# A change to a kernel

A Trainium2 kernel in raw Bass for eight cores. Each change is traced through the code before it is run; then its result is given, and at the end why.

## The inputs

From the reference program:

~~~python
D_MODEL = 1024
BATCH = 8
SEQ = 4096
DEPTH = 1
HEAD_DIM = 64
MIX_WIDTH = D_MODEL
ATTN_WIDTH = MIX_WIDTH // 2
SGU_WIDTH = MIX_WIDTH - ATTN_WIDTH
N_Q_HEADS = ATTN_WIDTH // HEAD_DIM
N_KV_HEADS = 2
Q_PER_KV = N_Q_HEADS // N_KV_HEADS
KV_WIDTH = N_KV_HEADS * HEAD_DIM
N_SGU_HEADS = 8
SGU_HEAD_DIM = SGU_WIDTH // N_SGU_HEADS
WINDOW = 128
BLOCK = 128
CHUNK = 128
NORM_EPS = 1e-5
NEG_INF = -1e30
SPLIT_SIZES = (ATTN_WIDTH, KV_WIDTH, KV_WIDTH, ATTN_WIDTH, SGU_WIDTH, SGU_WIDTH, SGU_WIDTH)
IN_WIDTH = sum(SPLIT_SIZES)
kernel_name = "hybrid_swa_sink_gmlp_parallel_heads"
def setup_inputs(seed: int = 0) -> dict:
    key = jax.random.key(seed)
    ks = jax.random.split(key, 12)
    f32 = jnp.float32
    x = jax.random.normal(ks[0], (BATCH, SEQ, D_MODEL), f32)
    norm_g = 1.0 + 0.02 * jax.random.normal(ks[1], (DEPTH, D_MODEL), f32)
    w_in = jax.random.normal(ks[2], (DEPTH, D_MODEL, IN_WIDTH), f32) * D_MODEL ** -0.5
    b_in = 0.02 * jax.random.normal(ks[3], (DEPTH, IN_WIDTH), f32)
    attn_sinks = 0.5 * jax.random.normal(ks[4], (DEPTH, N_Q_HEADS), f32)
    sgu_ln_g = 1.0 + 0.02 * jax.random.normal(ks[5], (DEPTH, SGU_WIDTH), f32)
    sgu_ln_b = 0.02 * jax.random.normal(ks[6], (DEPTH, SGU_WIDTH), f32)
    sgu_w = jax.random.normal(ks[7], (DEPTH, N_SGU_HEADS, CHUNK, CHUNK), f32) * CHUNK ** -0.5
    sgu_b = 1.0 + 0.02 * jax.random.normal(ks[8], (DEPTH, N_SGU_HEADS, CHUNK), f32)
    w_out = jax.random.normal(ks[9], (DEPTH, MIX_WIDTH, D_MODEL), f32) * MIX_WIDTH ** -0.5
    b_out = 0.02 * jax.random.normal(ks[10], (DEPTH, D_MODEL), f32)
    final_norm_g = 1.0 + 0.02 * jax.random.normal(ks[11], (D_MODEL,), f32)
    return {"x": x, "norm_g": norm_g, "w_in": w_in, "b_in": b_in,
            "attn_sinks": attn_sinks, "sgu_ln_g": sgu_ln_g, "sgu_ln_b": sgu_ln_b,
            "sgu_w": sgu_w, "sgu_b": sgu_b, "w_out": w_out, "b_out": b_out,
            "final_norm_g": final_norm_g}
~~~

## The kernel

This version passes the check below. Parts that the changes do not touch are left out, as marked.

~~~python
from contextlib import ExitStack
import numpy as np
import ml_dtypes
import concourse.bass as bass
import concourse.mybir as mybir
from concourse.bass_utils import run_bass_kernel_spmd
F32 = mybir.dt.float32
BF16 = mybir.dt.bfloat16
AF = mybir.ActivationFunctionType
ALU = mybir.AluOpType
D = 1024
T = 4096
NCORES = 8
NT = T // 128
NS = T // 512
INW = 2816
EPS = 1e-5
NCB = 22
CB_Q, CB_K, CB_V, CB_U, CB_VS, CB_ZS, CB_ZA = 0, 4, 5, 6, 10, 14, 18
FM = [0, 1, 2, 3, 4, 6, 7, 8, 9, 14, 15, 16, 17, 18, 19, 20, 21]
PA_G, PA_BIAS, PA_ID, PA_W = 0, 8, 25, 89
PB_SINK, PB_LNB, PB_LNG, PB_BV, PB_MZ, PB_MT, PB_MC, PB_W = 0, 4, 8, 12, 140, 204, 236, 300
PH_GELU, PH_SILU, PH_EXP = 0, 1, 2
PH_FUNC = (AF.Gelu, AF.Silu, AF.Exp)
LAT = 0.10
LAT_PE = 0.18
LAT_DMA = 1.6
DMA_US_PER_KB = 1.024 / 310.0
TABLE_US = 1.5
MODE_US = 0.10
class Bank:
    def __init__(self, cls, size=1):
        self.cls, self.size = cls, size
        self.at = None
        self.users = []
        self.left = 0
class Op:
    __slots__ = ("alts", "deps", "alloc", "uses", "prio", "phase", "gate", "mode", "dsem", "kb", "n", "left", "outs",
                 "eng", "fn", "fin", "index", "dval", "nready", "final", "after", "port")
    def __init__(self):
        self.outs = []
        self.fin = None
        self.final = False
class Graph:
    def __init__(self):
        self.ops = []
        self.lw = {}
        self.rd = {}
    def op(self, eng, fn, reads=(), writes=(), cost=0.1, prio=0.0, alloc=(), uses=(), phase=None, gate=None, mode=None,
           dsem=None, kb=0, final=False, after=(), port=False):
        o = Op()
        o.port = port
        o.alts = eng if isinstance(eng, dict) else {eng: (cost, fn)}
        deps = {}
        for k in reads:
            if k in self.lw:
                deps[id(self.lw[k])] = self.lw[k]
        for k in writes:
            if k in self.lw:
                deps[id(self.lw[k])] = self.lw[k]
            for r in self.rd.get(k, ()):
                deps[id(r)] = r
        for b in uses:
            w = b.users[0]
            deps[id(w)] = w
        o.deps = list(deps.values())
        o.after = tuple(after)
        o.alloc, o.uses = tuple(alloc), tuple(uses)
        for b in o.alloc:
            b.users.append(o)
        for b in o.uses:
            b.users.append(o)
        o.prio, o.phase, o.gate, o.mode, o.dsem, o.kb = prio, phase, gate, mode, dsem, kb
        o.n = len(self.ops)
        o.final = final
        for k in reads:
            self.rd.setdefault(k, []).append(o)
        for k in writes:
            self.lw[k] = o
            self.rd[k] = []
        self.ops.append(o)
        return o
class Scheduler:
    ENGS = ("pe", "act", "dve", "pool", "sp")
    CAPS = {"S": 4, "V": 2, "P": 4}
    PLACES = {"S": (0,), "V": (4, 6), "P": (6, 7, 5, 4)}
    def __init__(self, graph, warm, warmed):
        self.g, self.warm, self.warmed = graph, warm, warmed
    def run(self):
# ... lines 90 to 96 left out
        free = {e: 0.0 for e in self.ENGS}
# ... lines 98 to 109 left out
        dma_free = [0.0]
        mode = [None]
        port = [0.0]
        def now_ready(o):
            t = 0.0
            for d in o.deps:
                e = d.eng
                lat = 0.0 if (e == "pe" and "pe" in o.alts) else LAT_PE if e == "pe" else LAT
                t = max(t, d.fin + lat)
            o.nready = t
            for e in o.alts:
                avail[e].append(o)
        def pick_banks(o):
            t, got, taken = 0.0, [], set()
            for b in o.alloc:
                if used[b.cls] + b.size + sum(x.size for x, _ in got if x.cls == b.cls) > self.CAPS[b.cls]:
                    return None
                best = None
                for pref, i in enumerate(self.PLACES[b.cls]):
                    cells = range(i, i + b.size)
                    if any(bank_owner[c] is not None or c in taken for c in cells):
                        continue
                    ti = max(bank_t[c] for c in cells)
                    key = (max(ti, free["pe"]), pref)
                    if best is None or key < best[0]:
                        best = (key, i, ti)
                if best is None:
                    return None
                got.append((b, best[1]))
                taken.update(range(best[1], best[1] + b.size))
                t = max(t, best[2])
            return t, got
# ... lines 142 to 145 left out
        while done < len(ops):
            best = None
            cp = phases[cur[0]] if cur[0] < len(phases) else 1 << 30
            for e in self.ENGS:
                eb = None
                for o in avail[e]:
                    if o.phase is not None and o.phase > cp:
                        continue
                    if o.gate is not None and o.gate > cp:
                        nxt = phases[cur[0] + 1] if cur[0] + 1 < len(phases) else None
                        if not (o.gate == nxt and phase_left[cp] <= 1):
                            continue
                    banks = None
                    est = max(free[e], o.nready)
                    if o.alloc:
                        r = pick_banks(o)
                        if r is None:
                            continue
                        est, banks = max(est, r[0]), r[1]
                    if e == "pool" and o.dsem is None and o.alts[e][0] > 0.3 or e == "dve" and o.port:
                        est = max(est, port[0])
                    if len(o.alts) > 1:
                        mine = est + o.alts[e][0]
                        if any(max(free[x], o.nready) + c < mine - 1e-9 for x, (c, _) in o.alts.items() if x != e):
                            continue
                    key = (est, o.prio, o.n)
                    if eb is None or key[0] < eb[0][0] - 0.02 or (key[0] < eb[0][0] + 0.02 and key[1:] < eb[0][1:]):
                        eb = (key, o, e, banks)
                if eb is not None and (best is None or eb[0][0] < best[0][0]):
                    best = eb
            if best is None:
                raise RuntimeError("scheduler stuck at %d of %d" % (done, len(ops)))
            (est, _, _), o, e, banks = best
            cost, fn = o.alts[e]
            for x in o.alts:
                avail[x].remove(o)
            if e == "pe":
                if mode[0] != o.mode:
                    cost += MODE_US
                mode[0] = o.mode
            o.eng, o.fn = e, fn
            free[e] = est + cost
            if e == "pool" and o.dsem is None and cost > 0.3 or e == "dve" and o.port:
                port[0] = est + cost
            if o.dsem is not None:
                start = max(dma_free[0], est + cost + 0.5)
                dma_free[0] = start + o.kb * DMA_US_PER_KB
                o.fin = dma_free[0] + LAT_DMA
            else:
                o.fin = est + cost
            order[e].append(o)
            if banks:
                for b, i in banks:
                    b.at = i
                    used[b.cls] += b.size
# ... lines 201 to 231 left out
def emit(nc, order, eng_sem):
# ... lines 233 to 245 left out
        items = []
# ... lines 247 to 263 left out
    for e in merged:
        for o in merged[e]:
            if o.final:
                finals[id(o.dsem)] = (o.dsem, max(o.dval, finals.get(id(o.dsem), (None, 0))[1]))
    def run(engine, items):
        for fn, waits, inc in items:
            for sem, val in waits:
                engine.wait_ge(sem, val)
            fn(engine).then_inc(inc[0], inc[1])
    def sync(e):
        run(e, progs["sp"])
        for sem, val in finals.values():
            e.wait_ge(sem, val)
# ... lines 277 to 282 left out
def build_program():
    nc = bass.Bass("TRN2", target_bir_lowering=False)
    def din(name, shape, dt=F32):
        return nc.dram_tensor(name, list(shape), dt, kind="ExternalInput").ap()
    x_d = din("x", [T, D])
# ... lines 288 to 296 left out
    out_d = nc.dram_tensor("out", [T, D], F32, kind="ExternalOutput").ap()
    with ExitStack() as es:
        def sb(name, shape, dt):
            return es.enter_context(nc.sbuf_tensor(name, list(shape), dt))
        def sem(name):
            return es.enter_context(nc.semaphore(name))
        w_fm = sb("w_fm", [128, 17, 8, 128], BF16)
        w_vs = sb("w_vs", [128, 8, 512], BF16)
        w_v = sb("w_v", [128, 8, 128], BF16)
        w_out = sb("w_out_bf", [128, 8, D], BF16)
        xa = sb("xa", [128, 4, D], F32)
        xe = sb("xe", [128, 4, D], F32)
        xn = sb("xn", [128, 4, D], BF16)
        xT = sb("xT", [128, 2, 8, 512], BF16)
        qT = sb("qT", [128, 2, 4, 512], BF16)
        kT = sb("kT", [128, 12, 128], BF16)
        v_r = sb("v_r", [128, 12, 128], BF16)
        zaT = sb("zaT", [128, 4, 512], BF16)
        uT = sb("uT", [128, 4, 512], BF16)
        zsT = sb("zsT", [128, 4, 512], BF16)
        vs_f = sb("vs_f", [128, 3, 512], F32)
        vln = sb("vln", [128, 4, 512], BF16)
        PT = sb("PT", [128, 2, 2, 768], BF16)
        msk = sb("msk", [128, 2, 768], BF16)
        LR = sb("LR", [128, 2, 512], F32)
        mixT = sb("mixT", [128, 2, 8, 512], BF16)
        sgt = sb("sgt", [128, 2, 512], F32)
        junk = sb("junk", [128, D], BF16)
        ones64 = sb("ones64", [128, 64], BF16)
        esink = sb("esink", [128, 4], F32)
        bvs = sb("bvs_sb", [128, 512], F32)
        WT = sb("WT_bf", [128, 8, 128], BF16)
        Cmat = sb("Cmat", [128, 4, 128], F32)
        pa = sb("pack_a_sb", [128, PA_W], F32)
        pb = sb("pack_b_sb", [128, PB_W], F32)
# ... lines 332 to 335 left out
        mz, mt, mc = (pb[:, a:b].bitcast(BF16) for a, b in ((PB_MZ, PB_MT), (PB_MT, PB_MC), (PB_MC, PB_W)))
        bout = sb("bout_sb", [128, D], F32)
        gf = sb("gf_sb", [128, D], F32)
        nh = sb("neghalf", [128, 4], F32)
        dmy = sb("dmy", [128, 2], F32)
        st_ss = sb("st_ss", [128, 2, 4], F32)
        st_ms = sb("st_ms", [128, 2, 4], F32)
        st_rs = sb("st_rs", [128, 2, 4], F32)
        st_bn = sb("st_bn", [128, 3, 6], F32)
        st_mv = sb("st_mv", [128, 3, 2], F32)
        st_ve = sb("st_ve", [128, 3], F32)
        st_lr = sb("st_lr", [128, 3], F32)
        st_fs = sb("st_fs", [128, 4], F32)
        st_fm = sb("st_fm", [128, 4], F32)
        st_fr = sb("st_fr", [128, 4], F32)
        pp = es.enter_context(nc.psum_tensor("pp", [128, 8, 512], F32))
        def bank(h):
            return pp[:, h.at, :]
        def banks(h):
            return pp[:, h.at:h.at + h.size, :]
        eng_sem = {e: sem("s_" + e) for e in ("pe", "act", "dve", "pool")}
        d_xa = [sem(f"d_xa{i}") for i in range(4)]
        d_xe = [sem(f"d_xe{i}") for i in range(4)]
        d_st = [sem(f"d_st{i}") for i in range(4)]
        d_wo = [sem(f"d_wo{i}") for i in range(8)]
        d_ac = [sem(f"d_ac{i}") for i in range(4)]
        d_tr = [sem(f"d_tr{i}") for i in range(4)]
        G = Graph()
        d_once = []
        def load_const(key, dst, src, eng="act", kb=64, prio=0.0, after=()):
            s = sem(f"d_c{len(d_once)}")
            d_once.append(s)
            G.op(eng, lambda e: e.dma_start(out=dst, in_=src), writes=[key] if isinstance(key, str) else key, cost=0.5,
                 dsem=s, kb=kb, prio=prio, after=after)
        def warm(func):
            return lambda e: e.activation(out=dmy[:, 1:2], in_=dmy[:, 0:1], func=func)
        def load_xa(st, tt):
            after = [w_op[13 + 2 * tt]] if st == 1 else ()
            G.op("sp", lambda e: e.dma_start(out=xa[:, tt, :], in_=x_d[(4 * st + tt) * 128:(4 * st + tt + 1) * 128, :]),
                 writes=[("xa", tt)], cost=0.5, dsem=d_xa[tt], kb=512, prio=st - 1.5 + 0.01 * tt, after=after)
        for tt in range(4):
# ... lines 377 to 390 left out
            o = G.op("sp", lambda e: e.dma_start(out=stage, in_=win_d[cb]), writes=key, cost=0.5, dsem=s, kb=512,
                     prio=-1.4 + 0.01 * cb, after=[w_op[cb - 1]] if cb else ())
# ... lines 393 to 403 left out
        def square_x(st, tt):
            par = st % 2
            G.op("act", lambda e: e.activation(out=junk[:], in_=xa[:, tt, :], func=AF.Square, accum_out=st_ss[:, par, tt:tt + 1]),
                 reads=[("xa", tt)], writes=["junk", ("ss", par, tt)], cost=1.25, prio=(st - 1.0 if st > 1 else -2.0) + 0.01 * tt + 0.05)
        def rstd_x(st, tts):
            par = st % 2
            a, b = tts[0], tts[-1] + 1
            G.op("pool", lambda e: e.tensor_scalar(out=st_ms[:, par, a:b], in0=st_ss[:, par, a:b], scalar1=1.0 / D, scalar2=EPS,
                                                   op0=ALU.mult, op1=ALU.add),
                 reads=[("ss", par, t) for t in tts], writes=[("ms", par, t) for t in tts], cost=0.19, prio=st - 1.0 if st > 1 else -2.0)
            G.op("pool", lambda e: e.tensor_tensor(out=st_rs[:, par, a:b], in0=st_ms[:, par, a:b], in1=nh[:, 0:b - a], op=ALU.pow),
                 reads=[("ms", par, t) for t in tts] + ["nh"], writes=[("rs", par, t) for t in tts], cost=0.57, prio=st - 1.0 if st > 1 else -2.0)
        def scale_x(st, tt):
            par = st % 2
            fa = lambda e: e.activation(out=xn[:, tt % 4, :], in_=xa[:, tt, :], func=AF.Copy, scale=st_rs[:, par, tt:tt + 1])
            fd = lambda e: e.tensor_scalar(out=xn[:, tt % 4, :], in0=xa[:, tt, :], scalar1=st_rs[:, par, tt:tt + 1], scalar2=None,
                                           op0=ALU.mult)
            G.op({"act": (1.16, fa), "dve": (0.75, fd)}, None, reads=[("xa", tt), ("rs", par, tt)], writes=[("xn", tt % 4)],
                 prio=(st - 0.9 if st > 1 else -2.0) + 0.01 * tt, port=True)
            if st + 1 < NS:
                load_xa(st + 1, tt)
        def transpose_x(st, tt):
            xb = st % 2
            if st > 1:
                G.op("sp", lambda e: e.dma_start_transpose(out=xT[:, xb, :, tt * 128:(tt + 1) * 128], in_=xn[:, tt % 4, :]),
                     reads=[("xn", tt % 4)], writes=[("xT", xb, tt)], cost=0.5, dsem=d_tr[tt], kb=400, prio=st - 0.8 + 0.04 * tt)
                return
            h = Bank("P")
            def tr(e):
                pt = bank(h).bitcast(BF16).rearrange("p (c t) -> p c t", c=8)
                for c in range(8):
                    ins = e.transpose(pt[:, c, :], xn[:, tt % 4, c * 128:(c + 1) * 128], ident)
                return ins
            G.op("pe", tr, reads=[("xn", tt % 4), "c_ident"], cost=0.47, alloc=[h], prio=st - 0.8 + 0.04 * tt, mode="full")
            out = xT[:, xb, :, tt * 128:(tt + 1) * 128]
            def ps(h=h):
                return bank(h).bitcast(BF16).rearrange("p (c t) -> p c t", c=8)
            G.op({"dve": (0.68, lambda e: e.tensor_copy(out=out, in_=ps())), "act": (1.06, lambda e: e.activation(out=out, in_=ps(), func=AF.Copy))},
                 None, uses=[h], writes=[("xT", xb, tt)], prio=st - 0.79 + 0.04 * tt)
        def fm_group(st, cb, dst, key, func, prio):
            h = Bank("P")
            xb = st % 2
            def mm(e):
                for k in range(8):
                    ins = e.matmul(bank(h), lhsT=w_fm[:, FM.index(cb), k, :], rhs=xT[:, xb, k, :], start=(k == 0), stop=(k == 7))
                return ins
# ... lines 450 to 467 left out
            def mmv(e):
                for tt in range(4):
                    for k in range(8):
                        ins = e.matmul(bank(h)[:, tt * 128:(tt + 1) * 128], lhsT=xT[:, xb, k, tt * 128:(tt + 1) * 128],
                                       rhs=w_v[:, k, :], start=(k == 0), stop=(k == 7))
                return ins
            G.op("pe", mmv, reads=[("xT", xb, t) for t in range(4)] + [("w", CB_V)], cost=1.79, alloc=[h], prio=v0 + 0.3, mode="full")
            def vsrc(lo, a, b):
                return bank(h).rearrange("p (a c) -> p a c", a=4)[lo:lo + 64, a:b, :]
            def vop(lo, a, b, slot):
                G.op("dve", lambda e: e.tensor_tensor(out=v_r[lo:lo + 64, slot:slot + b - a, :], in0=vsrc(lo, a, b),
                                                      in1=bv_bc[lo:lo + 64].unsqueeze(1).to_broadcast([64, b - a, 128]), op=ALU.add),
                     uses=[h], reads=["c_bv"], writes=[("v", lo, slot + i) for i in range(b - a)], cost=0.15 + 0.134 * (b - a), prio=v0 + 0.3)
# ... lines 481 to 486 left out
        def vs_first(hs):
            for c in range(4):
                def mmvs(e, c=c):
                    for tt in range(4):
                        for k in range(8):
                            ins = e.matmul(bank(hs[tt])[:, c * 128:(c + 1) * 128], lhsT=xT[:, 0, k, tt * 128:(tt + 1) * 128],
                                           rhs=w_vs[:, k, c * 128:(c + 1) * 128], start=(k == 0), stop=(k == 7))
                    return ins
                G.op("pe", mmvs, reads=[("xT", 0, t) for t in range(4)] + [("w", CB_VS + c)],
                     writes=[("vs0", t) for t in range(4)], cost=1.8, alloc=hs if c == 0 else (),
                     uses=() if c == 0 else hs, prio=-0.38 + 0.02 * c, mode="full")
        def vs_tile(st, tt, h=None):
            xb, vb = st % 2, (4 * st + tt) % 3
            v0 = st - 0.38 + 0.02 * tt
            if h is None:
                h = Bank("P")
                def mmvs(e):
                    for k in range(8):
                        ins = e.matmul(bank(h), lhsT=xT[:, xb, k, tt * 128:(tt + 1) * 128], rhs=w_vs[:, k, :], start=(k == 0),
                                       stop=(k == 7))
                    return ins
                G.op("pe", mmvs, reads=[("xT", xb, tt)] + [("w", CB_VS + c) for c in range(4)], cost=1.73,
                     alloc=[h], prio=v0, mode="full")
            G.op("dve", lambda e: e.tensor_tensor(out=vs_f[:, vb, :], in0=bank(h), in1=bvs[:], op=ALU.add), uses=[h],
                 reads=([("vs0", tt)] if st == 0 else []) + ["c_bvs"], writes=[("vs_f", vb)], cost=0.68, prio=v0 - 0.3)
            G.op("act", lambda e: e.activation(out=vs_f[:, vb, :], in_=vs_f[:, vb, :], func=AF.Gelu), writes=[("vs_f", vb)],
                 cost=0.6, prio=v0 - 0.3, phase=3 * st + PH_GELU)
            G.op("dve", lambda e: e.bn_stats(out=st_bn[:, vb, :], in_=vs_f[:, vb, :]), reads=[("vs_f", vb)], writes=[("bn", vb)],
                 cost=0.69, prio=v0)
            G.op("dve", lambda e: e.bn_aggr(out=st_mv[:, vb, :], in_=st_bn[:, vb, :]), reads=[("bn", vb)], writes=[("mv", vb)],
                 cost=0.18, prio=v0)
            G.op("pool", lambda e: e.tensor_scalar(out=st_ve[:, vb:vb + 1], in0=st_mv[:, vb, 1:2], scalar1=1.0, scalar2=EPS,
                                                   op0=ALU.mult, op1=ALU.add),
                 reads=[("mv", vb)], writes=[("ve", vb)], cost=0.19, prio=v0)
            G.op("pool", lambda e: e.tensor_tensor(out=st_lr[:, vb:vb + 1], in0=st_ve[:, vb:vb + 1], in1=nh[:, 0:1], op=ALU.pow),
                 reads=[("ve", vb), "nh"], writes=[("lr", vb)], cost=0.57, prio=v0)
            G.op("dve", lambda e: e.tensor_scalar(out=vln[:, tt, :], in0=vs_f[:, vb, :], scalar1=st_mv[:, vb, 0:1],
                                                  scalar2=st_lr[:, vb:vb + 1], op0=ALU.subtract, op1=ALU.mult),
                 reads=[("vs_f", vb), ("mv", vb), ("lr", vb)], writes=[("vln", tt)], cost=0.55, prio=v0 + 0.1, port=True)
        def gelu_part(st):
            for c in range(4):
                fm_group(st, CB_U + c, uT[:, c, :], ("uT", c), AF.Gelu, st - 0.46 + 0.02 * c)
            hs = [Bank("P") if st == 0 else None for _ in range(4)]
            if st == 0:
                vs_first(hs)
            for tt in range(4):
                vs_tile(st, tt, hs[tt])
        def silu_part(st):
            for c in range(4):
                fm_group(st, CB_ZS + c, zsT[:, c, :], ("zsT", c), AF.Silu, st - 0.22 + 0.02 * c)
            for c in range(4):
                fm_group(st, CB_ZA + c, zaT[:, c, :], ("zaT", c), AF.Silu, st - 0.14 + 0.02 * c)
        def mix_part(st):
            mb = st % 2
            for jj in range(4):
                h = Bank("P")
                def mmg(e, jj=jj, h=h):
                    for pc in range(4):
                        for hh in range(2):
                            hd = 2 * jj + hh
                            ins = e.matmul(bank(h)[hh * 64:(hh + 1) * 64, pc * 128:(pc + 1) * 128],
                                           lhsT=vln[:, pc, hd * 64:(hd + 1) * 64], rhs=WT[:, hd, :], start=True, stop=True)
                    return ins
                v0 = st - 0.12 + 0.01 * jj
                G.op("pe", mmg, reads=[("vln", pc) for pc in range(4)] + ["WT"], cost=0.45, alloc=[h], prio=v0 - 5, mode="col")
                sb_ = jj % 2
                G.op("pool", lambda e, jj=jj: e.tensor_tensor(out=uT[:, jj, :], in0=uT[:, jj, :], in1=zsT[:, jj, :], op=ALU.mult),
                     reads=[("uT", jj), ("zsT", jj)], writes=[("uT", jj)], cost=1.27, prio=v0)
                G.op("dve", lambda e, jj=jj, h=h, sb_=sb_: e.scalar_tensor_tensor(
                    out=sgt[:, sb_, :].rearrange("p (c t) -> p c t", c=4), in0=bank(h).rearrange("p (c t) -> p c t", c=4),
                    scalar=lng[:, jj:jj + 1], in1=Cmat[:, jj, :].unsqueeze(1).to_broadcast([128, 4, 128]), op0=ALU.mult, op1=ALU.add),
                    uses=[h], reads=["c_lng", ("Cmat", jj)], writes=[("sgt", sb_)], cost=0.745, prio=v0 - 0.5)
                fn = lambda e, jj=jj, sb_=sb_: e.tensor_tensor(out=mixT[:, mb, 4 + jj, :], in0=sgt[:, sb_, :], in1=uT[:, jj, :], op=ALU.mult)
                G.op({"dve": (0.70, fn), "pool": (1.16, fn)}, None, reads=[("sgt", sb_), ("uT", jj)],
                     writes=[("mixS", mb, jj), ("mst", 2 * mb), ("mst", 2 * mb + 1)], prio=v0, port=True)
        def attention(st, j):
            n = 4 * st + j
            qb, mb = st % 2, st % 2
            ph = 3 * st + PH_EXP
            v0 = st + 0.1 * j
            p2 = n % 2
            first = n == 0
            s0, s1, s2 = ((n - 1) % 12, n % 12, (n + 1) % 12)
            S = Bank("S", 4)
            def mms(e):
                sv = banks(S)
                for q0, cs in ((0, (0, 3)), (1, (3, 4))):
                    for g in range(2):
                        gs = slice(g * 64, (g + 1) * 64)
                        for r, slot in ((0, s1), (1, s0)):
                            if first and r == 1:
                                continue
                            ins = e.matmul(sv[r * 64:(r + 1) * 64, 2 * g + q0, 0:128 * (cs[1] - cs[0])], lhsT=kT[gs, slot, r * 64:(r + 1) * 64],
# ... lines 580 to 593 left out
                def ex(e):
                    e.activation(out=PT[0:64, p2, :, 0:384], in_=banks(S)[0:64, 0::2, 0:384], func=AF.Exp, scale=0.125)
                    e.activation(out=PT[0:64, p2, :, 384:512], in_=banks(S)[0:64, 1::2, 0:128], func=AF.Exp, scale=0.125)
                    return e.activation(out=PT[64:128, p2, :, 512:768], in_=banks(S)[64:128, 1::2, 128:384], func=AF.Exp, scale=0.125)
                def mk(e):
                    e.tensor_tensor(out=PT[0:64, p2, :, 0:512], in0=PT[0:64, p2, :, 0:512], in1=msk[0:64, :, 0:512], op=ALU.mult)
                    return e.tensor_tensor(out=PT[64:128, p2, :, 512:768], in0=PT[64:128, p2, :, 512:768], in1=msk[64:128, :, 512:768], op=ALU.mult)
            else:
                def ex(e):
                    return e.activation(out=PT[:, p2, :, :].rearrange("p g (b c) -> p (g b) c", b=2), in_=banks(S)[:, :, 0:384], func=AF.Exp, scale=0.125)
                def mk(e):
                    return e.tensor_tensor(out=PT[:, p2, :, :], in0=PT[:, p2, :, :], in1=msk[:], op=ALU.mult)
            G.op("act", ex, uses=[S], writes=[("PT", p2)], cost=2.0 if first else 1.47, prio=v0 - 0.5, phase=ph)
            G.op("dve", mk, reads=["msk"], writes=[("PT", p2)], cost=0.96, prio=v0 - 0.5, port=True)
            V = Bank("V", 2)
            def mmpv(e):
# ... lines 610 to 627 left out
                return ins
            vkeys = [("v", 0, s1), ("v", 64, s2), ("v", 64, s1)] + ([] if first else [("v", 0, s0)])
            G.op("pe", mmpv, reads=[("PT", p2)] + vkeys + ["ones64"],
                 cost=0.80, alloc=[V], prio=v0 - 11, mode="col")
            lb = n % 2
            def lnop(e):
                for c in range(4):
                    ins = e.activation(out=LR[:, lb, c * 128:(c + 1) * 128].rearrange("p (h q) -> p h q", h=2),
                                       in_=banks(V)[:, :, 256 + c * 64:320 + c * 64], func=AF.Ln, bias=esink[:, c:c + 1])
                return ins
            G.op("act", lnop, uses=[V], reads=["esink"], writes=[("LR", lb)], cost=1.25, prio=v0 - 0.6, phase=ph)
            G.op("act", lambda e: e.activation(out=LR[:, lb, :], in_=LR[:, lb, :], func=AF.Exp, scale=-1.0), reads=[("LR", lb)],
                 writes=[("LR", lb)], cost=0.63, prio=v0 - 0.6, phase=ph)
            G.op("pool", lambda e: e.tensor_tensor(out=LR[:, lb, :].rearrange("p (c q) -> p c q", c=4),
                                                   in0=LR[:, lb, :].rearrange("p (c q) -> p c q", c=4),
                                                   in1=zaT[:, :, j * 128:(j + 1) * 128], op=ALU.mult),
                 reads=[("LR", lb)] + [("zaT", c) for c in range(4)], writes=[("LR", lb)], cost=1.15, prio=v0 - 0.5)
            G.op("dve", lambda e: e.tensor_tensor(out=mixT[:, mb, 0:4, j * 128:(j + 1) * 128].rearrange("p c (h q) -> p c h q", h=2),
                                                  in0=banks(V)[:, :, 0:256].rearrange("p h (c q) -> p c h q", c=4),
                                                  in1=LR[:, lb, :].rearrange("p (c h q) -> p c h q", c=4, h=2), op=ALU.mult),
                 uses=[V], reads=[("LR", lb)], writes=[("mixA", mb, j), ("mst", 2 * mb), ("mst", 2 * mb + 1)], cost=0.69, prio=v0 - 0.6)
        def load_xe(n):
            s = n % 4
            st = n // 4
            G.op("sp", lambda e: e.dma_start(out=xe[:, s, :], in_=x_d[n * 128:(n + 1) * 128, :]), writes=[("xe", s, 0), ("xe", s, 1)],
                 cost=0.5, dsem=d_xe[s], kb=512, prio=st + 0.2 + 0.1 * s)
            G.op("pool", lambda e: e.dma_start(out=xe[:, s, :], in_=bout[:], accum_op=ALU.add), reads=["c_bout"],
                 writes=[("xe", s, 0), ("xe", s, 1)], cost=0.8, dsem=d_ac[s], kb=700, prio=st + 0.4 + 0.1 * s)
        def out_tile(n):
            st, tt, s = n // 4, n % 4, n % 4
            mb = st % 2
            v0 = st + 1.0 + 0.12 * tt
            if st == NS - 1:
                v0 = st + 0.3 + 0.1 * tt
            for hf in range(2):
                h = Bank("P")
                def mmo(e, hf=hf, h=h):
                    for ec in range(8):
                        ins = e.matmul(bank(h), lhsT=mixT[:, mb, ec, tt * 128:(tt + 1) * 128], rhs=w_out[:, ec, hf * 512:(hf + 1) * 512],
                                       start=(ec == 0), stop=(ec == 7))
                    return ins
                G.op("pe", mmo, reads=[("mixA", mb, tt)] + [("mixS", mb, jj) for jj in range(4)] + [("w_out", k) for k in range(8)],
                     cost=1.73, alloc=[h], prio=v0 + 0.05 * hf, mode="full")
                G.op("dve", lambda e, hf=hf, h=h: e.tensor_tensor(out=xe[:, s, hf * 512:(hf + 1) * 512], in0=bank(h),
                                                                  in1=xe[:, s, hf * 512:(hf + 1) * 512], op=ALU.add),
                     uses=[h], writes=[("xe", s, hf)], cost=0.68, prio=v0 - 0.5)
            G.op("act", lambda e: e.activation(out=junk[:], in_=xe[:, s, :], func=AF.Square, accum_out=st_fs[:, s:s + 1]),
                 reads=[("xe", s, 0), ("xe", s, 1)], writes=["junk", ("fs", s)], cost=1.25, prio=v0)
            G.op("pool", lambda e: e.tensor_scalar(out=st_fm[:, s:s + 1], in0=st_fs[:, s:s + 1], scalar1=1.0 / D, scalar2=EPS,
                                                   op0=ALU.mult, op1=ALU.add), reads=[("fs", s)], writes=[("fm", s)], cost=0.19, prio=v0)
            G.op("pool", lambda e: e.tensor_tensor(out=st_fr[:, s:s + 1], in0=st_fm[:, s:s + 1], in1=nh[:, 0:1], op=ALU.pow),
                 reads=[("fm", s), "nh"], writes=[("fr", s)], cost=0.57, prio=v0)
            G.op("dve", lambda e: e.scalar_tensor_tensor(out=xe[:, s, :], in0=xe[:, s, :], scalar=st_fr[:, s:s + 1], in1=gf[:],
                                                         op0=ALU.mult, op1=ALU.mult),
                 reads=[("fr", s), "c_gf"], writes=[("xe", s, 0), ("xe", s, 1)], cost=1.29, prio=v0, port=True)
            G.op("sp", lambda e: e.dma_start(out=out_d[n * 128:(n + 1) * 128, :], in_=xe[:, s, :]),
                 reads=[("xe", s, 0), ("xe", s, 1)], cost=0.5, dsem=d_xe[s], kb=512, prio=v0, final=True)
        def setup_late():
            stage_w = LR[:].rearrange("p a (h t) -> p (a h) t", t=128)
            load_const([("LR", 0), ("LR", 1)], stage_w, wT_d, eng="sp", kb=512, prio=-0.95, after=[w_op[21]])
            load_const(["c_sink", "c_lnb", "c_lng", "c_bv", "c_mask"], pb[:], pb_d, eng="sp", kb=134, prio=-1.4 + 0.055)
            load_const("c_bvs", bvs[:], bvs_d, eng="sp", kb=256, prio=-1.4 + 0.125)
            load_const("c_bsB", Cmat[:], bsB_d, eng="sp", kb=256, prio=-0.94, after=[w_op[21]])
            G.op("dve", lambda e: e.tensor_tensor(out=WT[:], in0=stage_w, in1=mc.unsqueeze(1).to_broadcast([128, 8, 128]), op=ALU.mult),
                 reads=[("LR", 0), ("LR", 1), "c_mask"], writes=["WT"], cost=1.2, prio=-0.3)
            G.op("act", lambda e: e.activation(out=esink[:], in_=pb[:, PB_SINK:PB_SINK + 4], func=AF.Exp), reads=["c_sink"], writes=["esink"], cost=0.25,
                 prio=0, phase=PH_EXP)
            for g in range(2):
                G.op("dve", lambda e, g=g: e.tensor_copy(out=msk[:, g, 0:512].rearrange("p (c q) -> p c q", c=4),
                                                         in_=mz.unsqueeze(1).to_broadcast([128, 4, 128])),
                     reads=["c_mask"], writes=["msk"], cost=0.4, prio=-0.3, port=True)
                G.op("dve", lambda e, g=g: e.tensor_copy(out=msk[:, g, 512:768].rearrange("p (c q) -> p c q", c=4),
                                                         in_=mt.unsqueeze(1).to_broadcast([128, 4, 64])),
                     reads=["c_mask"], writes=["msk"], cost=0.3, prio=-0.3, port=True)
            h = Bank("P")
            def cmat_mm(e):
                for jj in range(4):
                    for hh in range(2):
                        ins = e.matmul(bank(h)[hh * 64:(hh + 1) * 64, jj * 128:(jj + 1) * 128], lhsT=ones64[:, :], rhs=WT[:, 2 * jj + hh, :],
                                       start=True, stop=True)
                return ins
            G.op("pe", cmat_mm, reads=["ones64", "WT"], alloc=[h], cost=0.6, prio=-0.3, mode="col")
            def cm(e):
                for jj in range(4):
                    ins = e.scalar_tensor_tensor(out=Cmat[:, jj, :], in0=bank(h)[:, jj * 128:(jj + 1) * 128], scalar=lnb[:, jj:jj + 1],
                                                 in1=Cmat[:, jj, :], op0=ALU.mult, op1=ALU.add)
                return ins
            G.op("dve", cm, uses=[h], reads=["c_lnb"], writes=["c_bsB"] + [("Cmat", jj) for jj in range(4)], cost=1.3, prio=-0.3)
            load_const("c_bout", bout[:], bout_d, eng="sp", kb=512, prio=-0.3, after=[w_op[21]])
            load_const("c_gf", gf[:], gf_d, eng="sp", kb=512, prio=-0.3, after=[w_op[21]])
        def load_w_out():
            wout_v = wout_d.rearrange("(k p) c -> k p c", p=128)
            for k in range(8):
                G.op("pool", lambda e, k=k: e.dma_start(out=w_out[:, k, :], in_=wout_v[k]), reads=[("w", 21)], writes=[("w_out", k)],
                     dsem=d_wo[k], kb=512, cost=0.6, prio=-0.1)
        for cb in range(NCB):
            load_w(cb)
        for tt in range(4):
# ... lines 726 to 735 left out
        for st in range(NS):
# ... lines 737 to 747 left out
            if st > 0:
                for tt in range(4):
                    load_xe(4 * (st - 1) + tt)
                    out_tile(4 * (st - 1) + tt)
            for j in range(4):
                attention(st, j)
            if st + 1 < NS:
                gelu_part(st + 1)
                silu_part(st + 1)
                mix_part(st + 1)
        for tt in range(4):
            load_xe(4 * (NS - 1) + tt)
            out_tile(4 * (NS - 1) + tt)
        sched = Scheduler(G, warm, warmed)
        order = sched.run()
        global _MAKESPAN, _ORDER
        _MAKESPAN, _ORDER = sched.makespan, order
# ... lines 765 to 769 left out
    w_out = np.asarray(inp["w_out"])[0]
# ... lines 771 to 785 left out
    def words(m):
        return np.ascontiguousarray(m.astype(ml_dtypes.bfloat16)).view(f32)
# ... lines 788 to 797 left out
_NC_CACHE = {}
# ... lines 799 to 813 left out
~~~

## The check

Each version is built for the chip and then run in the instruction-level simulator with its race detector on. The run must end, and the outputs must be finite and agree with the reference within bounds. A version can fail by a data race, a semaphore race, a deadlock, NaN or inf, wrong values, a read of memory that it has not written, or a refusal by the build. The simulator fills memory that was never written with NaN and refuses most reads of bytes that still belong to an earlier tile. The race detector takes semaphore waits and drains, with what follows from them, as order. Queue order serves between TensorE's matmuls and transposes, except in the row-tile case below; on another engine it does not order a compute instruction's write after an earlier compute instruction's read, whatever the distance. It also counts as data races, when nothing orders them, two engines on one PSUM bank and 32-partition quadrant, reads included; two matmuls from different row tiles of one tiling mode into one bank and quadrant; and two Pool instructions in which different Q7 cores both read or both write the same 16 partitions, the cores being counted from each operand's start partition. A wait on an engine's compute instruction covers its earlier compute instructions. Most reads of SBUF or PSUM bytes last written under another tensor's name are refused, padding included.

## Change 1, to the kernel above

~~~diff
--- before.py
+++ after.py
@@ -36,7 +36,7 @@
         self.left = 0
 class Op:
     __slots__ = ("alts", "deps", "alloc", "uses", "prio", "phase", "gate", "mode", "dsem", "kb", "n", "left", "outs",
-                 "eng", "fn", "fin", "index", "dval", "nready", "final", "after", "port")
+                 "eng", "fn", "fin", "index", "dval", "nready", "final", "after", "port", "lat")
     def __init__(self):
         self.outs = []
         self.fin = None
@@ -47,9 +47,9 @@
         self.lw = {}
         self.rd = {}
     def op(self, eng, fn, reads=(), writes=(), cost=0.1, prio=0.0, alloc=(), uses=(), phase=None, gate=None, mode=None,
-           dsem=None, kb=0, final=False, after=(), port=False):
+           dsem=None, kb=0, final=False, after=(), port=False, lat=LAT_DMA):
         o = Op()
-        o.port = port
+        o.port, o.lat = port, lat
         o.alts = eng if isinstance(eng, dict) else {eng: (cost, fn)}
         deps = {}
         for k in reads:
@@ -119,6 +119,8 @@
             o.nready = t
             for e in o.alts:
                 avail[e].append(o)
+        def shares(o, e):
+            return e == "pool" and o.dsem is None and o.alts[e][0] > 0.3 or e == "dve" and o.port
         def pick_banks(o):
             t, got, taken = 0.0, [], set()
             for b in o.alloc:
@@ -162,11 +164,11 @@
                         if r is None:
                             continue
                         est, banks = max(est, r[0]), r[1]
-                    if e == "pool" and o.dsem is None and o.alts[e][0] > 0.3 or e == "dve" and o.port:
+                    if shares(o, e):
                         est = max(est, port[0])
                     if len(o.alts) > 1:
                         mine = est + o.alts[e][0]
-                        if any(max(free[x], o.nready) + c < mine - 1e-9 for x, (c, _) in o.alts.items() if x != e):
+                        if any(max(free[x], o.nready, port[0] if shares(o, x) else 0.0) + c < mine - 1e-9 for x, (c, _) in o.alts.items() if x != e):
                             continue
                     key = (est, o.prio, o.n)
                     if eb is None or key[0] < eb[0][0] - 0.02 or (key[0] < eb[0][0] + 0.02 and key[1:] < eb[0][1:]):
@@ -185,12 +187,12 @@
                 mode[0] = o.mode
             o.eng, o.fn = e, fn
             free[e] = est + cost
-            if e == "pool" and o.dsem is None and cost > 0.3 or e == "dve" and o.port:
+            if shares(o, e):
                 port[0] = est + cost
             if o.dsem is not None:
                 start = max(dma_free[0], est + cost + 0.5)
                 dma_free[0] = start + o.kb * DMA_US_PER_KB
-                o.fin = dma_free[0] + LAT_DMA
+                o.fin = dma_free[0] + o.lat
             else:
                 o.fin = est + cost
             order[e].append(o)
@@ -314,13 +316,14 @@
         zaT = sb("zaT", [128, 4, 512], BF16)
         uT = sb("uT", [128, 4, 512], BF16)
         zsT = sb("zsT", [128, 4, 512], BF16)
-        vs_f = sb("vs_f", [128, 3, 512], F32)
+        vs_f = sb("vs_f", [128, 4, 512], F32)
         vln = sb("vln", [128, 4, 512], BF16)
         PT = sb("PT", [128, 2, 2, 768], BF16)
         msk = sb("msk", [128, 2, 768], BF16)
         LR = sb("LR", [128, 2, 512], F32)
         mixT = sb("mixT", [128, 2, 8, 512], BF16)
         sgt = sb("sgt", [128, 2, 512], F32)
+        raw = xn[:].rearrange("p a b -> p (a b)").bitcast(F32).rearrange("p (c t) -> p c t", c=4)
         junk = sb("junk", [128, D], BF16)
         ones64 = sb("ones64", [128, 64], BF16)
         esink = sb("esink", [128, 4], F32)
@@ -341,10 +344,10 @@
         st_ss = sb("st_ss", [128, 2, 4], F32)
         st_ms = sb("st_ms", [128, 2, 4], F32)
         st_rs = sb("st_rs", [128, 2, 4], F32)
-        st_bn = sb("st_bn", [128, 3, 6], F32)
-        st_mv = sb("st_mv", [128, 3, 2], F32)
-        st_ve = sb("st_ve", [128, 3], F32)
-        st_lr = sb("st_lr", [128, 3], F32)
+        st_bn = sb("st_bn", [128, 4, 6], F32)
+        st_mv = sb("st_mv", [128, 4, 2], F32)
+        st_ve = sb("st_ve", [128, 4], F32)
+        st_lr = sb("st_lr", [128, 4], F32)
         st_fs = sb("st_fs", [128, 4], F32)
         st_fm = sb("st_fm", [128, 4], F32)
         st_fr = sb("st_fr", [128, 4], F32)
@@ -426,7 +429,7 @@
             xb = st % 2
             if st > 1:
                 G.op("sp", lambda e: e.dma_start_transpose(out=xT[:, xb, :, tt * 128:(tt + 1) * 128], in_=xn[:, tt % 4, :]),
-                     reads=[("xn", tt % 4)], writes=[("xT", xb, tt)], cost=0.5, dsem=d_tr[tt], kb=400, prio=st - 0.8 + 0.04 * tt)
+                     reads=[("xn", tt % 4)], writes=[("xT", xb, tt)], cost=0.5, dsem=d_tr[tt], kb=400, lat=4.0, prio=st - 0.8 + 0.04 * tt)
                 return
             h = Bank("P")
             def tr(e):
@@ -496,7 +499,7 @@
                      writes=[("vs0", t) for t in range(4)], cost=1.8, alloc=hs if c == 0 else (),
                      uses=() if c == 0 else hs, prio=-0.38 + 0.02 * c, mode="full")
         def vs_tile(st, tt, h=None):
-            xb, vb = st % 2, (4 * st + tt) % 3
+            xb, vb = st % 2, (4 * st + tt) % 4
             v0 = st - 0.38 + 0.02 * tt
             if h is None:
                 h = Bank("P")
@@ -506,7 +509,7 @@
                                        stop=(k == 7))
                     return ins
                 G.op("pe", mmvs, reads=[("xT", xb, tt)] + [("w", CB_VS + c) for c in range(4)], cost=1.73,
-                     alloc=[h], prio=v0, mode="full")
+                     alloc=[h], prio=v0, mode="full", gate=3 * st - 1)
             G.op("dve", lambda e: e.tensor_tensor(out=vs_f[:, vb, :], in0=bank(h), in1=bvs[:], op=ALU.add), uses=[h],
                  reads=([("vs0", tt)] if st == 0 else []) + ["c_bvs"], writes=[("vs_f", vb)], cost=0.68, prio=v0 - 0.3)
             G.op("act", lambda e: e.activation(out=vs_f[:, vb, :], in_=vs_f[:, vb, :], func=AF.Gelu), writes=[("vs_f", vb)],
@@ -548,7 +551,7 @@
                                            lhsT=vln[:, pc, hd * 64:(hd + 1) * 64], rhs=WT[:, hd, :], start=True, stop=True)
                     return ins
                 v0 = st - 0.12 + 0.01 * jj
-                G.op("pe", mmg, reads=[("vln", pc) for pc in range(4)] + ["WT"], cost=0.45, alloc=[h], prio=v0 - 5, mode="col")
+                G.op("pe", mmg, reads=[("vln", pc) for pc in range(4)] + ["WT", ("Cmat", jj)], cost=0.45, alloc=[h], prio=v0 - 5, mode="col")
                 sb_ = jj % 2
                 G.op("pool", lambda e, jj=jj: e.tensor_tensor(out=uT[:, jj, :], in0=uT[:, jj, :], in1=zsT[:, jj, :], op=ALU.mult),
                      reads=[("uT", jj), ("zsT", jj)], writes=[("uT", jj)], cost=1.27, prio=v0)
@@ -562,8 +565,9 @@
         def attention(st, j):
             n = 4 * st + j
             qb, mb = st % 2, st % 2
-            ph = 3 * st + PH_EXP
-            v0 = st + 0.1 * j
+            last = st == NS - 1
+            ph = 3 * (st - 1 if last else st) + PH_EXP
+            v0 = st - 1 + 0.5 + 0.1 * j if last else st + 0.1 * j
             p2 = n % 2
             first = n == 0
             s0, s1, s2 = ((n - 1) % 12, n % 12, (n + 1) % 12)
@@ -638,6 +642,12 @@
             G.op("act", lnop, uses=[V], reads=["esink"], writes=[("LR", lb)], cost=1.25, prio=v0 - 0.6, phase=ph)
             G.op("act", lambda e: e.activation(out=LR[:, lb, :], in_=LR[:, lb, :], func=AF.Exp, scale=-1.0), reads=[("LR", lb)],
                  writes=[("LR", lb)], cost=0.63, prio=v0 - 0.6, phase=ph)
+            if last:
+                G.op("dve", lambda e: e.tensor_tensor(out=raw[:, :, j * 128:(j + 1) * 128].rearrange("p c (h q) -> p c h q", h=2),
+                                                      in0=banks(V)[:, :, 0:256].rearrange("p h (c q) -> p c h q", c=4),
+                                                      in1=LR[:, lb, :].rearrange("p (c h q) -> p c h q", c=4, h=2), op=ALU.mult),
+                     uses=[V], reads=[("LR", lb)], writes=[("raw", j)] + [("xn", i) for i in range(4)], cost=0.69, prio=v0 - 0.6)
+                return
             G.op("pool", lambda e: e.tensor_tensor(out=LR[:, lb, :].rearrange("p (c q) -> p c q", c=4),
                                                    in0=LR[:, lb, :].rearrange("p (c q) -> p c q", c=4),
                                                    in1=zaT[:, :, j * 128:(j + 1) * 128], op=ALU.mult),
@@ -646,16 +656,28 @@
                                                   in0=banks(V)[:, :, 0:256].rearrange("p h (c q) -> p c h q", c=4),
                                                   in1=LR[:, lb, :].rearrange("p (c h q) -> p c h q", c=4, h=2), op=ALU.mult),
                  uses=[V], reads=[("LR", lb)], writes=[("mixA", mb, j), ("mst", 2 * mb), ("mst", 2 * mb + 1)], cost=0.69, prio=v0 - 0.6)
+        def gate_last():
+            mb = (NS - 1) % 2
+            for c in range(4):
+                fn = lambda e, c=c: e.tensor_tensor(out=mixT[:, mb, c, :], in0=raw[:, c, :], in1=zaT[:, c, :], op=ALU.mult)
+                G.op({"dve": (0.70, fn), "pool": (1.16, fn)}, None, reads=[("raw", j) for j in range(4)] + [("zaT", c)],
+                     writes=[("mixA", mb, j) for j in range(4)] if c == 0 else [("mixC", c)], prio=NS - 1.6 + 0.01 * c, port=True)
         def load_xe(n):
             s = n % 4
             st = n // 4
-            G.op("sp", lambda e: e.dma_start(out=xe[:, s, :], in_=x_d[n * 128:(n + 1) * 128, :]), writes=[("xe", s, 0), ("xe", s, 1)],
-                 cost=0.5, dsem=d_xe[s], kb=512, prio=st + 0.2 + 0.1 * s)
-            G.op("pool", lambda e: e.dma_start(out=xe[:, s, :], in_=bout[:], accum_op=ALU.add), reads=["c_bout"],
-                 writes=[("xe", s, 0), ("xe", s, 1)], cost=0.8, dsem=d_ac[s], kb=700, prio=st + 0.4 + 0.1 * s)
+            if st == NS - 1:
+                r, sems, keys = xa, d_ac, [("xa", s)]
+            else:
+                r, sems, keys = xe, d_ac, [("xe", s, 0), ("xe", s, 1)]
+                G.op("sp", lambda e: e.dma_start(out=xe[:, s, :], in_=x_d[n * 128:(n + 1) * 128, :]), writes=keys,
+                     cost=0.5, dsem=d_xe[s], kb=512, prio=st + 0.2 + 0.1 * s)
+            G.op("pool", lambda e: e.dma_start(out=r[:, s, :], in_=bout[:], accum_op=ALU.add), reads=["c_bout"],
+                 writes=keys, cost=0.95, dsem=sems[s], kb=700, lat=2.5, prio=st + 0.4 + 0.1 * s)
         def out_tile(n):
             st, tt, s = n // 4, n % 4, n % 4
             mb = st % 2
+            r, rk, dst_ = (xa, "xh", d_st) if st == NS - 1 else (xe, "xe", d_xe)
+            rin = [("xa", s)] if st == NS - 1 else []
             v0 = st + 1.0 + 0.12 * tt
             if st == NS - 1:
                 v0 = st + 0.3 + 0.1 * tt
@@ -666,22 +688,22 @@
                         ins = e.matmul(bank(h), lhsT=mixT[:, mb, ec, tt * 128:(tt + 1) * 128], rhs=w_out[:, ec, hf * 512:(hf + 1) * 512],
                                        start=(ec == 0), stop=(ec == 7))
                     return ins
-                G.op("pe", mmo, reads=[("mixA", mb, tt)] + [("mixS", mb, jj) for jj in range(4)] + [("w_out", k) for k in range(8)],
+                G.op("pe", mmo, reads=[("mixA", mb, tt)] + ([("mixC", c) for c in (1, 2, 3)] if st == NS - 1 else []) + [("mixS", mb, jj) for jj in range(4)] + [("w_out", k) for k in range(8)],
                      cost=1.73, alloc=[h], prio=v0 + 0.05 * hf, mode="full")
-                G.op("dve", lambda e, hf=hf, h=h: e.tensor_tensor(out=xe[:, s, hf * 512:(hf + 1) * 512], in0=bank(h),
-                                                                  in1=xe[:, s, hf * 512:(hf + 1) * 512], op=ALU.add),
-                     uses=[h], writes=[("xe", s, hf)], cost=0.68, prio=v0 - 0.5)
-            G.op("act", lambda e: e.activation(out=junk[:], in_=xe[:, s, :], func=AF.Square, accum_out=st_fs[:, s:s + 1]),
-                 reads=[("xe", s, 0), ("xe", s, 1)], writes=["junk", ("fs", s)], cost=1.25, prio=v0)
+                G.op("dve", lambda e, hf=hf, h=h: e.tensor_tensor(out=r[:, s, hf * 512:(hf + 1) * 512], in0=bank(h),
+                                                                  in1=r[:, s, hf * 512:(hf + 1) * 512], op=ALU.add),
+                     uses=[h], reads=rin, writes=[(rk, s, hf)], cost=0.68, prio=v0 - 0.5)
+            G.op("act", lambda e: e.activation(out=junk[:], in_=r[:, s, :], func=AF.Square, accum_out=st_fs[:, s:s + 1]),
+                 reads=[(rk, s, 0), (rk, s, 1)], writes=["junk", ("fs", s)], cost=1.25, prio=v0)
             G.op("pool", lambda e: e.tensor_scalar(out=st_fm[:, s:s + 1], in0=st_fs[:, s:s + 1], scalar1=1.0 / D, scalar2=EPS,
                                                    op0=ALU.mult, op1=ALU.add), reads=[("fs", s)], writes=[("fm", s)], cost=0.19, prio=v0)
             G.op("pool", lambda e: e.tensor_tensor(out=st_fr[:, s:s + 1], in0=st_fm[:, s:s + 1], in1=nh[:, 0:1], op=ALU.pow),
                  reads=[("fm", s), "nh"], writes=[("fr", s)], cost=0.57, prio=v0)
-            G.op("dve", lambda e: e.scalar_tensor_tensor(out=xe[:, s, :], in0=xe[:, s, :], scalar=st_fr[:, s:s + 1], in1=gf[:],
+            G.op("dve", lambda e: e.scalar_tensor_tensor(out=r[:, s, :], in0=r[:, s, :], scalar=st_fr[:, s:s + 1], in1=gf[:],
                                                          op0=ALU.mult, op1=ALU.mult),
-                 reads=[("fr", s), "c_gf"], writes=[("xe", s, 0), ("xe", s, 1)], cost=1.29, prio=v0, port=True)
-            G.op("sp", lambda e: e.dma_start(out=out_d[n * 128:(n + 1) * 128, :], in_=xe[:, s, :]),
-                 reads=[("xe", s, 0), ("xe", s, 1)], cost=0.5, dsem=d_xe[s], kb=512, prio=v0, final=True)
+                 reads=[("fr", s), "c_gf"], writes=[(rk, s, 0), (rk, s, 1)], cost=1.29, prio=v0, port=True)
+            G.op("sp", lambda e: e.dma_start(out=out_d[n * 128:(n + 1) * 128, :], in_=r[:, s, :]),
+                 reads=[(rk, s, 0), (rk, s, 1)], cost=0.5, dsem=dst_[s], kb=512, prio=v0, final=True)
         def setup_late():
             stage_w = LR[:].rearrange("p a (h t) -> p (a h) t", t=128)
             load_const([("LR", 0), ("LR", 1)], stage_w, wT_d, eng="sp", kb=512, prio=-0.95, after=[w_op[21]])
@@ -706,7 +728,7 @@
                         ins = e.matmul(bank(h)[hh * 64:(hh + 1) * 64, jj * 128:(jj + 1) * 128], lhsT=ones64[:, :], rhs=WT[:, 2 * jj + hh, :],
                                        start=True, stop=True)
                 return ins
-            G.op("pe", cmat_mm, reads=["ones64", "WT"], alloc=[h], cost=0.6, prio=-0.3, mode="col")
+            G.op("pe", cmat_mm, reads=["ones64", "WT"], alloc=[h], cost=0.6, prio=-9, mode="col")
             def cm(e):
                 for jj in range(4):
                     ins = e.scalar_tensor_tensor(out=Cmat[:, jj, :], in0=bank(h)[:, jj * 128:(jj + 1) * 128], scalar=lnb[:, jj:jj + 1],
@@ -751,6 +773,8 @@
                     out_tile(4 * (st - 1) + tt)
             for j in range(4):
                 attention(st, j)
+            if st == NS - 1:
+                gate_last()
             if st + 1 < NS:
                 gelu_part(st + 1)
                 silu_part(st + 1)
~~~

### Trace

1. Hunks in diff order.
- `Op`/`Graph.op`: new field `lat`, default `LAT_DMA`.
- Scheduler: `shares` factors the port test, and the rival engine's estimate includes `port[0]`. `o.fin` uses `o.lat`.
- `vs_f` 3 to 4 slots. `raw` is an F32 view of `xn`. `st_bn/mv/ve/lr` go to 4 slots, and `vb` is taken `% 4`.
- `transpose_x`: `lat=4.0`. Matmul of `vs_tile`: `gate=3*st-1`.
- `mmg` reads `("Cmat", jj)`.
- `attention`: for st=7, phase 3*6+2=20 and an earlier prio. The result goes to `raw` (keys `raw`, `xn`), without the `zaT` product.
- `gate_last`: writes `mixT[:,1,c,:]` from `raw` and `zaT`.
- `load_xe`: for st=7 no load; bout is accumulated into `xa[s]` on `d_ac[s]`.
- `out_tile`: st=7 works in `xa`, keys `xh`, store on `d_st`.
- `cmat_mm` prio -9. `gate_last` is called at st=7.

2. Scheduler hunk. `lat` and `shares` alter only estimates, hence the order. In the alternatives test, can both engines reject an op for ever? Each is rejected only if the other is strictly cheaper, and the rival's figure now has the port term. The P-bank time is absent from both figures, and no op with alternatives allocates. The cheaper engine always keeps the op. Closed.

3. Space. Printed tensors in bytes per partition: w_fm 34816, w_vs 8192, w_v 2048, w_out 16384, xa 16384, xe 16384, xn 8192, xT 16384, qT 8192, kT 3072, v_r 3072, zaT+uT+zsT 12288, vs_f 8192, vln 4096, PT 6144, msk 3072, LR 4096, mixT 16384, sgt 4096, junk 2048, ones64 128, esink 16, bvs 2048, WT 2048, Cmat 2048, pa 356, pb 1200, bout 4096, gf 4096, small ones about 330. The sum is about 209900. The Trainium skill's SBUF page gives about 208 KiB usable. About 3 KB remain. Lines 332-335 are left out; the printed sum fits.

4. `vs_f` slots. st=1: vb 0..3, the slots of st=0. The DVE add writes `("vs_f", vb)`, so it waits for the vln op of st=0 that reads it. `bn`, `mv`, `ve`, `lr` have the same index in key and address. Gate: st=1 gives 2, st=7 gives 20, the EXP phase of the previous stripe. The bank is drained by the DVE add, which has no phase, so the bank is freed. Closed.

5. `Cmat` read by `mmg`. `cm` writes `("Cmat", jj)` and needs one P bank of its own. The new dependency keeps `mmg` from taking a bank whose `scalar_tensor_tensor` would wait for `cm`. No cycle appears: `cmat_mm` needs only `ones64` and `WT`.

6. `raw`. 4*1024 bf16 = 8192 bytes = 2048 F32 = 4 x 512. Slice j is [128,4,128] split into (2,64), equal to the other operands. Can it overwrite `xn` under a transpose? It writes all four `("xn", i)`, and the transposes of stripe 7 read those keys with `dsem=d_tr`. They must be recorded before attention(7), since `gelu_part(7)` is recorded at st=6 and needs `xT`. Each write waits for its readers. The bytes stay under the name `xn`. Input V is PSUM on DVE, one PSUM input, legal.

7. Phase of attention(7): 20, with attention(6). Does it need anything from phases 21 or 22? It no longer reads `zaT`. Q, K and V of stripe 7 come from `qkv`, whose body is partly left out. `PT`, `LR` and banks S and V cycle as before. No printed line makes a cycle.

8. `gate_last`. c=0 writes `("mixA",1,0..3)`; c=1..3 write only `("mixC",c)`. RAW: `mmo` of st=7 reads mixA and the three mixC keys, complete. WAR: `mixT[:,1,1..3,:]` was read by `mmo` of st=5 under `mixA`, and no direct dependency exists for c=1..3. Is it ordered otherwise? The gate waits on `zaT(c)` of stripe 7, written by a Silu after the ZA matmul (prio 6.86 and up, phase 22). `mmo` of st=5 has prio 6.0 to 6.41 and no phase, and is ready once stripe 5 is mixed, so it stands far ahead on the PE queue. The wait chain PE, ACT, gate covers it. It rests on order, yet a comfortable one.

9. Residual bytes for st=7. `load_xa(7, tt)` loads rows (28+tt)*128 into `xa[tt]`, the same rows that `load_xe` used to fetch. No `load_xa(8)` exists. The accumulate writes `("xa", s)` and so waits for `square_x(7)` and `scale_x(7)`. The DVE adds carry `rin = [("xa", s)]`, so they wait for the accumulate. Data order is sound. F32 accumulate from Pool is software-generated, as accumulation requires.

10. Its semaphore: `r, sems, keys = xa, d_ac, [("xa", s)]`, while the other branch is `xe, d_ac`. Before the change, accumulates on `d_ac[s]` formed a chain: accumulate(n), DVE adds, final multiply, store, load of `xe[s]`, accumulate(n+4). Each was complete and waited for before the next was issued. What replaces the chain for st=7? Only `("xa", s)` and `c_bout`. Accumulate(28+s) has no dependency on accumulate(24+s), nor on accumulate(20+s).

11. Timing by numbers. Accumulate(28+s) becomes ready once `scale_x(7, s)` ends, prio 6.1. Accumulate(24+s) must wait for the store of tile 20+s, whose matmuls have prio near 6, then for the load. The picker compares `est` first, so prio 7.4 does not hold the early one back on an idle Pool. Both add 16 to one semaphore.
- Order 5, 6, 7: the wait for accumulate 6 is 7*16=112 over stripes 0..6. With both in flight, engine increments of number 7 can fill that count before all of number 6 has landed.
- Order 5, 7, 6: number 7 owns 112 and number 6 owns 128. The wait of tile 20+s for 96 can be filled from number 7 if 5 has not been waited for. A direct wait for 112 can be met by a mix of 7 and 6.
The Trainium skill's DMA page says two DMAs in flight sharing one semaphore can pass a wait early, and asks for one semaphore per in-flight slot.

12. Can something else order them? A DVE wait for 128 taken first would cover both, but that depends on the schedule. Pool order is issue order; nothing on Pool waits for the completion of an accumulate except through the out-tile stages. `emit` is partly left out, so whether it adds a wait for the previous increment on a semaphore is unseen. The printed `run` emits only `waits` drawn for each op, and every other reused DMA semaphore is already chained through data keys.

13. `d_st` for stores of st=7: the author kept these off `d_xe`, where stripe 6's loads and stores can still be in flight. Its other uses are in partly omitted `load_w`, early staging long consumed. The stores end in `finals`. Reading `xh` keys after the multiply is complete.

14. Weighing. Shapes, space, aliasing of `xn`, RAW of `mixT` and the phases close. The `mixC` WAR closes by queue position. The `d_ac[s]` sharing does not close on any printed line: accumulates of stripes 6 and 7 are unordered while counting on one semaphore. The forecast is a semaphore race, met before any value is wrong. The residual doubt is an unseen wait in `emit` or a schedule that happens to cover it.

Verdict before the run: it fails with a semaphore race (chance of passing: 17 in 100).

### Result

The version failed with a semaphore race.

~~~text
SemaphoreRace: Pool (I-6159) increments semaphore 124:d_ac0 from 96 to 112 and is not ordered after DVE (I-5493)'s wait for it >= 96, which can be met by Pool (I-6124) (incremented it to 96) and also by this update: on hardware the wait may pass after either.
~~~

## Trying a fix

Steps 10 and 11 found it, order 5, 7, 6: I-6124 is tile 20's accumulate, I-6159 tile 28's, I-5493 a tile-20 DVE wait. The `sems` line set it off. Stripe 7 needs its own counters; ordering its accumulates instead would undo the early start. No other printed semaphore shows the slip.

~~~diff
--- before.py
+++ after.py
@@ -364,4 +364,5 @@
         d_ac = [sem(f"d_ac{i}") for i in range(4)]
         d_tr = [sem(f"d_tr{i}") for i in range(4)]
+        d_ah = [sem(f"d_ah{i}") for i in range(4)]
         G = Graph()
         d_once = []
@@ -667,5 +668,5 @@
             st = n // 4
             if st == NS - 1:
-                r, sems, keys = xa, d_ac, [("xa", s)]
+                r, sems, keys = xa, d_ah, [("xa", s)]
             else:
                 r, sems, keys = xe, d_ac, [("xe", s, 0), ("xe", s, 1)]
~~~

Each `d_ah[s]` gains one increment of 16, so nothing else can meet its wait; `d_ac[s]` keeps stripes 0 to 6, chained through the `xe` keys. The schedule does not read semaphores, so its order stays. Four more fit in 256. The remaining risk is a fault hidden so far: the `mixC` writes, ordered only through queue position, or the reuse of `d_st`, whose first uses are likely in left-out lines. Passing is the likelier outcome. Chance of passing: 84 in 100.

The patched version passed the check.

The run confirms that four counters of their own for stripe 7's accumulates, `d_ah`, remove the race, and that no hidden fault was reported; the patched version was not run on a chip. The patch cures the fault, adds no dependency and keeps the early accumulates, at the price of four semaphores. Chaining them behind stripe 6's would mend it too, but delay them. The first uses of `d_st` remain a guess at left-out lines.

## Why change 1 failed

Before the change, the `xe` keys chained all eight accumulates of a slot. The deciding rule is in the Trainium skill's DMA page: up to 16 engines add their +1 separately, so two DMAs in flight on one semaphore can satisfy a wait before the earlier has landed. A chip could add into `xe` before the bias accumulate has landed; not run.

The trace in hindsight. The forecast was right. Steps 10 and 11 decided it: the lost dependency and the shared counter. The space total in step 3 recounts to 209900 bytes, leaving about 2,900.

Step 12 left open whether `emit` adds a protecting wait; the result shows that none covers this pair. Step 13's "early staging long consumed" is a guess about left-out lines of `load_w`. Step 8's `mixC` reuse of `mixT` rests on queue position; the patched version has the same lines, and the detector raised nothing there.

To carry over. When a DMA that shares a completion semaphore is moved to another buffer, check that it is still ordered after every wait on the earlier counts, or after the increments that those waits count. The old buffer's dependencies may have been the only thing keeping the increments apart.
